# A change to a kernel

A Trainium2 kernel in Tile for eight cores. Each change is traced through the code before it is run; then its result is given, and at the end why.

## The inputs

From the reference program:

~~~python
D_MODEL = 1024
BATCH = 1
SEQ = 512
DEPTH = 1
HEAD_DIM = 64
N_RWKV_HEADS = 8
RWKV_WIDTH = N_RWKV_HEADS * HEAD_DIM
DECAY_LORA = 64
AAA_LORA = 64
GATE_LORA = 128
GN_EPS = 64e-5
N_Q_HEADS = 8
N_KV_HEADS = 2
Q_PER_KV = N_Q_HEADS // N_KV_HEADS
ATTN_WIDTH = N_Q_HEADS * HEAD_DIM
KV_WIDTH = N_KV_HEADS * HEAD_DIM
WINDOW = 128
BLOCK = 128
RWKV_COLS = 3 * RWKV_WIDTH + DECAY_LORA + AAA_LORA + GATE_LORA
ATTN_COLS = ATTN_WIDTH + 2 * KV_WIDTH
IN_COLS = RWKV_COLS + ATTN_COLS
MIX_WIDTH = RWKV_WIDTH + ATTN_WIDTH
D_FF = 2816
NORM_EPS = 1e-5
kernel_name = 'hymba_rwkv7_swa_sink_macaron'
_first_inputs = setup_float32
_narrow_inputs = setup_float32
~~~

The reference program's inputs, by name, type and shape, before any split over the cores:

~~~text
x: bfloat16 [1, 512, 1024]
norm_ffn1: bfloat16 [1, 1024]
ffn1_gate: bfloat16 [1, 1024, 2816]
ffn1_up: bfloat16 [1, 1024, 2816]
ffn1_down: bfloat16 [1, 2816, 1024]
norm_mix: bfloat16 [1, 1024]
w_in: bfloat16 [1, 1024, 2560]
b_in_attn: bfloat16 [1, 768]
rwkv_shift_mix: bfloat16 [1, 1792]
rwkv_w0: bfloat16 [1, 512]
rwkv_w2: bfloat16 [1, 64, 512]
rwkv_a0: bfloat16 [1, 512]
rwkv_a2: bfloat16 [1, 64, 512]
rwkv_g2: bfloat16 [1, 128, 512]
rwkv_k_k: bfloat16 [1, 512]
rwkv_k_a: bfloat16 [1, 512]
rwkv_r_k: bfloat16 [1, 8, 64]
rwkv_ln_w: bfloat16 [1, 512]
rwkv_ln_b: bfloat16 [1, 512]
attn_sinks: bfloat16 [1, 8]
w_out: bfloat16 [1, 1024, 1024]
norm_ffn2: bfloat16 [1, 1024]
ffn2_gate: bfloat16 [1, 1024, 2816]
ffn2_up: bfloat16 [1, 1024, 2816]
ffn2_down: bfloat16 [1, 2816, 1024]
norm_final: bfloat16 [1024]
~~~

## The kernel

This version passes the check below.

~~~python
import math
import concourse.bass as bass
from concourse import mybir
BF = mybir.dt.bfloat16
F32 = mybir.dt.float32
ACT = mybir.ActivationFunctionType
OP = mybir.AluOpType
ENG = mybir.EngineType
AX = mybir.AxisListType
GROUPS = [list(range(8))]
ALL = ("core_a", "core_b", "hbm")
NB = 4
G = 2
NG = NB // G
T = 128
EM = math.exp(-0.5)
def input_shard_spec():
    cols3 = (None, None, ALL)
    vec = (None, ALL)
    return {
        "ffn1_gate": cols3, "ffn1_up": cols3, "ffn1_down": (None, ALL, None),
        "ffn2_gate": cols3, "ffn2_up": cols3, "ffn2_down": (None, ALL, None),
        "w_out": cols3, "norm_mix": vec, "norm_ffn2": vec, "norm_final": (ALL,),
        "rwkv_w0": vec, "rwkv_a0": vec, "rwkv_k_k": vec, "rwkv_k_a": vec,
        "rwkv_ln_w": vec, "rwkv_ln_b": vec, "rwkv_r_k": (None, ALL, None),
        "rwkv_w2": cols3, "rwkv_a2": cols3, "rwkv_g2": cols3, "attn_sinks": vec,
    }
def kernel(tc, ins, outs):
    nc = tc.nc
    V, S, P, PE, SP = nc.vector, nc.scalar, nc.gpsimd, nc.tensor, nc.sync
    from contextlib import ExitStack
    with ExitStack() as ctx:
        cp = ctx.enter_context(tc.sbuf_pool(name="const", bufs=1))
        bp = ctx.enter_context(tc.sbuf_pool(name="blk", bufs=1))
        wp = ctx.enter_context(tc.sbuf_pool(name="work", bufs=2))
        pm = ctx.enter_context(tc.psum_pool(name="ps", bufs=8))
        def const(shape, dt, name):
            return cp.tile(shape, dt, name=name)
        def blk(shape, dt, name, b):
            return bp.tile(shape, dt, name=f"{name}{b}", tag=f"{name}{b}")
        def work(shape, dt, name):
            return wp.tile(shape, dt, name=name, tag=name)
        def one(shape, dt, name):
            return bp.tile(shape, dt, name=name, tag=name)
        def sm(shape=(128, 512), dt=F32):
            return pm.tile(list(shape), dt, name="ps", tag="ps")
        pid = SP.partition_id()
        warm = const([128, 512], BF, "warm")
        V.memset(warm[:], 1.0)
        tbl = const([128, 1], F32, "tbl")
        S.activation(out=tbl[:], in_=warm[:, 0:1], func=ACT.Tanh)
        def keep_warm(n, cols=512):
            ps = sm()
            for _i in range(n):
                PE.matmul(ps[:, 0:cols], lhsT=warm[:, 0:128], rhs=warm[:, 0:cols], start=True, stop=True)
        x_sb = [blk([128, 1024], BF, "x", b) for b in range(NB)]
        x_in = ins["x"][0]
        def load_x(b):
            SP.dma_start(out=x_sb[b][:], in_=x_in[b * T:(b + 1) * T, :])
        load_x(0)
        g1r = const([8, 128], BF, "g1r")
        SP.dma_start(out=g1r[:], in_=ins["norm_ffn1"][0].rearrange("(k p) -> k p", p=128))
        wg = [const([128, 8, 352], BF, f"wg{i}") for i in range(2)]
        wu = [const([128, 8, 352], BF, f"wu{i}") for i in range(2)]
        wd = [const([128, 3, 1024], BF, f"wd{i}") for i in range(2)]
        def load_ffn_gu(i, hs=(0, 1)):
            n = f"ffn{i + 1}"
            for h in hs:
                for w, src in ((wg, "_gate"), (wu, "_up")):
                    SP.dma_start(out=w[i][:, h * 4:h * 4 + 4, :],
                                 in_=ins[n + src][0, h * 512:(h + 1) * 512, :].rearrange("(k p) f -> p k f", p=128))
        def load_ffn_d(i):
            n = f"ffn{i + 1}"
            SP.dma_start(out=wd[i][:, 0:2, :], in_=ins[n + "_down"][0, 0:256, :].rearrange("(k p) d -> p k d", p=128))
            SP.dma_start(out=wd[i][0:96, 2, :], in_=ins[n + "_down"][0, 256:352, :])
        load_ffn_gu(0, (0,))
        load_x(1)
        load_ffn_gu(0, (1,))
        load_ffn_d(0)
        load_x(2)
        load_x(3)
        win = const([128, 8, 640], BF, "win")
        w_in = ins["w_in"][0].rearrange("(k p) c -> p k c", p=128)
        def win_load(dst, start, n):
            return SP.dma_start(out=win[:, :, dst:dst + n], in_=w_in[:, :, bass.ds(start, n)])
        def after(dma, inst, reason):
            tc.add_manual_dep(dma.ins, inst.ins.name, mybir.DependencyInfo(mybir.DependencyClass.Sync, mybir.DependencyReason.DATA), reason=reason)
        o64 = pid * 64
        kv64 = (pid // 4) * 64
        xs = const([128, NB, 128], BF, "xs")
        SP.dma_start(out=xs[:], in_=x_in[:, bass.ds(pid * 128, 128)].rearrange("(b p) d -> p b d", p=128))
        prm = const([128, 4], BF, "prm")
        SP.dma_start(out=prm[:, 0:1], in_=ins["norm_mix"][0].rearrange("(p o) -> p o", o=1))
        SP.dma_start(out=prm[:, 1:2], in_=ins["norm_ffn2"][0].rearrange("(p o) -> p o", o=1))
        SP.dma_start(out=prm[:, 2:3], in_=ins["attn_sinks"][0:1, :].broadcast_to([128, 1]))
        SP.dma_start(out=win[:, :, 384:640], in_=w_in[:, :, 1536:1792])
        for j in range(2):
            win_load(192 + 64 * j, o64 + 512 * j, 64)
        bc = const([128, 1088], BF, "bc")
        abias, mixrk, mix16, mixa = bc[:, 0:192], bc[:, 192:320], bc[:, 320:640], bc[:, 448:512]
        kkbc, kabc, rkbc, lnwb, lnbb, gfbc = (bc[:, 640 + 64 * j:704 + 64 * j + (64 if j == 5 else 0)] for j in range(6))
        lw = const([65, 2, 64], BF, "lw")
        TAs = [const([65, 2, G * T], BF, f"TA{g}") for g in range(NG)]
        g2 = const([128, 64], BF, "g2")
        bc_at = []
        def load_bc(n):
            for pos, src in bc_at[:n]:
                SP.dma_start(out=bc[:, pos:pos + src.shape[1]], in_=src.broadcast_to([128, src.shape[1]]))
            del bc_at[:n]
        def load_rest():
            after(win_load(320, o64 + 1024, 64), st["sent"], "these loads stay behind the first exchange")
            win_load(0, o64 + 1792, 64)
            mixv, bat = ins["rwkv_shift_mix"], ins["b_in_attn"]
            bc_src = [bat[0:1, bass.ds(o64, 64)], bat[0:1, bass.ds(kv64 + 512, 64)], bat[0:1, bass.ds(kv64 + 640, 64)]]
            bc_src += [mixv[0:1, bass.ds(o64, 64)], mixv[0:1, bass.ds(o64 + 512, 64)]]
            bc_src += [mixv[0:1, bass.ds(o64 + 1024, 64)], mixv[0:1, 1536:1792]]
            bc_src += [ins[n][0:1, :] for n in ("rwkv_k_k", "rwkv_k_a")] + [ins["rwkv_r_k"][0]]
            bc_src += [ins[n][0:1, :] for n in ("rwkv_ln_w", "rwkv_ln_b")] + [ins["norm_final"][:].rearrange("(o d) -> o d", o=1)]
            pos = 0
            for src in bc_src:
                bc_at.append((pos, src))
                pos += src.shape[1]
            bc_at.append(bc_at.pop(0))
            bc_at.append(bc_at.pop(0))
            bc_at.append(bc_at.pop(0))
            load_bc(4)
        def load_rest2():
            after(win_load(64, kv64 + 2304, 64), st["sent"], "these loads stay behind the second exchange")
            win_load(128, kv64 + 2432, 64)
            SP.dma_start(out=lw[0:64, 0, :], in_=ins["rwkv_w2"][0])
            SP.dma_start(out=lw[0:64, 1, :], in_=ins["rwkv_a2"][0])
            SP.dma_start(out=lw[64:65, 0, :], in_=ins["rwkv_w0"][0:1, :])
            SP.dma_start(out=lw[64:65, 1, :], in_=ins["rwkv_a0"][0:1, :])
            SP.dma_start(out=g2[:], in_=ins["rwkv_g2"][0])
            load_bc(9)
        wout = const([128, 8, 128], BF, "wout")
        def load_late():
            gate = SP.dma_start(out=wout[0:64, :, :], in_=ins["w_out"][0, 512:1024, :].rearrange("(r p) d -> p r d", p=64))
            after(gate, st["gate"], "weights of the later stages stay out of the way of the exchanges")
            SP.dma_start(out=wout[64:128, :, :], in_=ins["w_out"][0, 0:512, :].rearrange("(r p) d -> p r d", p=64))
            load_ffn_gu(1)
            load_ffn_d(1)
        def tri(ap, n, op, keep, fill, mult, step):
            P.memset(ap, keep)
            P.affine_select(out=ap, in_=ap, compare_op=op, fill=fill, base=0, pattern=[[step, n]], channel_multiplier=mult)
        id32 = const([128, 128], F32, "id32")
        tri(id32[:], 128, OP.not_equal, 0.0, 1.0, 1, -1)
        idb = const([128, 128], BF, "idb")
        V.tensor_copy(out=idb[:], in_=id32[:])
        g1c = const([128, 8], F32, "g1c")
        idq = const([128, 128], BF, "idq")
        V.tensor_scalar(out=idq[:], in0=id32[:], scalar1=0.25, scalar2=None, op0=OP.mult)
        red1k = const([128, 2], BF, "red1k")
        P.memset(red1k[:], 1.0 / 1024)
        onesb = const([128, 128], BF, "onesb")
        P.memset(onesb[:], 1.0)
        mh = const([128, 2], F32, "mh")
        P.memset(mh[:], -0.5)
        mask4 = const([128, 512], BF, "mask4")
        maskl = const([128, 128], BF, "maskl")
        amask = const([128, 4, 128], BF, "amask")
        shm32 = const([128, 128], F32, "shm32")
        shm = const([128, 128], BF, "shm")
        she32 = const([128, 128], F32, "she32")
        she = const([128, 128], BF, "she")
        half = const([128, 2], F32, "half")
        cums = const([128, 256], F32, "cums")
        pf32 = const([128, 4], F32, "pf32")
        sinkc = pf32[:, 2:3]
        def consts_1():
            pg1 = sm((128, 8), BF)
            PE.transpose(pg1[:], g1r[:], idb[0:8, 0:8])
            V.tensor_copy(out=g1c[:], in_=pg1[:])
        def consts_2():
            for g in range(NG):
                P.memset(TAs[g][64:65, :, :], 1.0)
            for i in range(4):
                tri(mask4[:, i * 128:(i + 1) * 128], 128, OP.is_gt if i % 2 == 0 else OP.is_ge, 1.0, 0.0, -1, 1)
            tri(maskl[:], 128, OP.is_gt, 1.0, 0.0, 1, -1)
            P.memset(amask[:, 0, :], -1e30)
            tri(amask[:, 1, :], 128, OP.is_ge, 0.0, -1e30, 1, -1)
            tri(amask[:, 2, :], 128, OP.is_gt, 0.0, -1e30, -1, 1)
            tri(amask[:, 3, :], 128, OP.is_ge, 0.0, -1e30, 1, -1)
            P.memset(shm32[:], 0.0)
            P.affine_select(out=shm32[:], in_=shm32[:], compare_op=OP.not_equal, fill=1.0, base=1, pattern=[[-1, 128]], channel_multiplier=1)
            P.affine_select(out=shm32[:], in_=shm32[:], compare_op=OP.not_equal, fill=-1.0, base=0, pattern=[[-1, 128]], channel_multiplier=1)
            P.memset(she32[:], 0.0)
            P.affine_select(out=she32[:], in_=she32[:], compare_op=OP.not_equal, fill=1.0, base=-127, pattern=[[-1, 128]], channel_multiplier=1)
            P.memset(half[:], 1.0)
            P.affine_select(out=half[:, 0:1], in_=half[:, 0:1], compare_op=OP.is_gt, fill=0.0, base=-63, pattern=[[0, 1]], channel_multiplier=1)
            P.affine_select(out=half[:, 1:2], in_=half[:, 1:2], compare_op=OP.is_ge, fill=0.0, base=63, pattern=[[0, 1]], channel_multiplier=-1)
        def consts_3():
            V.tensor_copy(out=shm[:], in_=shm32[:])
            V.tensor_copy(out=she[:], in_=she32[:])
            V.tensor_scalar(out=cums[:, 0:128], in0=mask4[:, 128:256], scalar1=half[:, 1:2], scalar2=None, op0=OP.subtract)
            V.tensor_scalar(out=cums[:, 128:256], in0=mask4[:, 0:128], scalar1=half[:, 1:2], scalar2=None, op0=OP.subtract)
            V.tensor_copy(out=pf32[:, 0:3], in_=prm[:, 0:3])
            V.tensor_scalar(out=pf32[:, 3:4], in0=prm[:, 2:3], scalar1=-1.0, scalar2=None, op0=OP.mult)
        st = {}
        def late_consts():
            ps = sm()
            PE.matmul(ps[:, 0:64], lhsT=onesb[:], rhs=g2[:], start=True, stop=True)
            V.tensor_scalar(out=g2s[:], in0=ps[:, 0:64], scalar1=0.5, scalar2=None, op0=OP.mult)
            P.tensor_scalar(out=nkk[:], in0=kkbc, scalar1=-1.0, scalar2=None, op0=OP.mult)
        g2s = const([128, 64], F32, "g2s")
        nkk = const([128, 64], F32, "nkk")
        def ffn(i, b, hT):
            pg, pu = sm(), sm()
            for k in range(8):
                PE.matmul(pg[:, 0:352], lhsT=hT[:, k, 0:T], rhs=wg[i][:, k, :], start=(k == 0), stop=(k == 7))
                PE.matmul(pu[:, 0:352], lhsT=hT[:, k, 0:T], rhs=wu[i][:, k, :], start=(k == 0), stop=(k == 7))
                if k % 2 == 1 and k < 7:
                    yield
            rs = st["rs", i, b][:]
            rr = work([128, 2], F32, "rr")
            V.tensor_scalar(out=rr[:, 0:1], in0=rs, scalar1=0.5, scalar2=None, op0=OP.mult)
            V.tensor_tensor(out=rr[:, 1:2], in0=rs, in1=rs, op=OP.mult)
            th = work([128, 352], F32, "th")
            S.activation(out=th[:], in_=pg[:, 0:352], func=ACT.Tanh, scale=rr[:, 0:1])
            t2 = work([128, 352], F32, "t2")
            V.scalar_tensor_tensor(out=t2[:], in0=th[:], scalar=1.0, in1=pg[:, 0:352], op0=OP.add, op1=OP.mult)
            act = work([128, 352], BF, "act")
            V.scalar_tensor_tensor(out=act[:], in0=pu[:, 0:352], scalar=rr[:, 1:2], in1=t2[:], op0=OP.mult, op1=OP.mult)
            yield
            pt = sm((128, 3, 128), BF)
            for j in range(3):
                n = 128 if j < 2 else 96
                PE.transpose(pt[0:n, j, :], act[:, j * 128:j * 128 + n], idb[:])
            aT = work([128, 3, T], BF, "aT")
            S.activation(out=aT[:, 0:2, :], in_=pt[:, 0:2, :], func=ACT.Copy)
            V.tensor_copy(out=aT[0:96, 2, :], in_=pt[0:96, 2, :])
            yield
            pd = work([128, 8, 128], BF, "pd")
            for h in range(2):
                ps = sm()
                for j in range(3):
                    n = 128 if j < 2 else 96
                    PE.matmul(ps[:], lhsT=aT[0:n, j, :], rhs=wd[i][0:n, j, h * 512:(h + 1) * 512], start=(j == 0), stop=(j == 2))
                dst = pd[:, h * 4:(h + 1) * 4, :]
                src = ps[:].rearrange("p (a t) -> p a t", a=4)
                if h == 0:
                    S.activation(out=dst, in_=src, func=ACT.Copy)
                else:
                    st["sent"] = V.tensor_copy(out=dst, in_=src)
            r = blk([128, 8, T], BF, "rv", b)
            with tc.collective(replica_groups=GROUPS, shared_outs=[r[:]], sems=1, stream=f"a2a{i}_{b}") as cc:
                inc = cc.remote_dma_broadcast_einops(r[:], pd[:], remote_sem=cc.sems[0], rearrange="R p S t -> S p R t")
                cc.wait_inc(cc.sems[0], inc, acquire=[r[:]])
            st["r", i, b] = r
            yield
        def gather(src, b, i, n):
            r = blk([128, 8, n], BF, f"ga{0 if i == 3 else i}_", b)
            with tc.collective(replica_groups=GROUPS, shared_outs=[r[:]], sems=1, stream=f"ag{i}_{b}") as cc:
                inc = cc.remote_dma_broadcast_einops(r[:], src[:], remote_sem=cc.sems[0], repeat="R p t -> S p R t")
                cc.wait_inc(cc.sems[0], inc, acquire=[r[:]])
            return r
        def rstd_of(recv):
            ss = work([128, 1], F32, "ss")
            V.tensor_reduce(out=ss[:], in_=recv[:, :, 128:129], axis=AX.XY, op=OP.add)
            r = work([128, 1], F32, "rstd")
            P.tensor_tensor(out=r[:], in0=ss[:], in1=mh[:, 0:1], op=OP.pow)
            return r
        def s_norm1(b):
            xb = x_sb[b]
            junk = work([128, 1024], BF, "xn")
            ssq = work([128, 1], F32, "ssq")
            S.activation(out=junk[:], in_=xb[:], func=ACT.Square, scale=1.0 / 32, accum_out=ssq[:])
            ms = work([128, 1], F32, "ms")
            V.tensor_scalar(out=ms[:], in0=ssq[:], scalar1=1e-5, scalar2=None, op0=OP.add)
            r = work([128, 1], F32, "rstd")
            P.tensor_tensor(out=r[:], in0=ms[:], in1=mh[:, 0:1], op=OP.pow)
            st["rs", 0, b] = r
            yield
        def s_ffn1(b):
            hT = work([128, 8, T], BF, "hT")
            for h in range(2):
                pt = sm((128, 4, 128), BF)
                for k in range(4):
                    PE.transpose(pt[:, k, :], x_sb[b][:, (h * 4 + k) * 128:(h * 4 + k + 1) * 128], idb[:])
                if h == 0:
                    V.tensor_tensor(out=hT[:, 0:4, :], in0=pt[:], in1=g1c[:, 0:4].unsqueeze(2).broadcast_to([128, 4, 128]), op=OP.mult)
                else:
                    for k in range(4):
                        S.activation(out=hT[:, 4 + k, :], in_=pt[:, k, :], func=ACT.Copy, scale=g1c[:, 4 + k:5 + k])
            yield
            yield from ffn(0, b, hT)
        def reduce_ag(ps, b, gcol, res_name, agi):
            sq = work([128, T], BF, "sq")
            S.activation(out=sq[:], in_=ps, func=ACT.Square)
            pl = blk([128, 130], BF, f"pl{agi}_", b)
            V.tensor_scalar(out=pl[:, 0:128], in0=ps, scalar1=pf32[:, gcol:gcol + 1], scalar2=None, op0=OP.mult)
            res = blk([128, T], BF, res_name, b)
            S.activation(out=res[:], in_=ps, func=ACT.Copy)
            st[res_name, b] = res
            return sq, pl
        def send_ag(sq, pl, b, agi):
            p2 = sm()
            PE.matmul(p2[:, 0:2], lhsT=sq[:], rhs=red1k[:], start=True, stop=True)
            st["gate"] = V.tensor_scalar(out=pl[:, 128:130], in0=p2[:, 0:2], scalar1=1e-5 / 8, scalar2=None, op0=OP.add)
            return gather(pl, b, agi, 130)
        def s_red1(b):
            r = st["r", 0, b]
            ps = sm()
            for k in range(8):
                PE.matmul(ps[:, 0:T], lhsT=r[:, k, :], rhs=idq[:], start=(k == 0), stop=False)
            PE.matmul(ps[:, 0:T], lhsT=xs[:, b, :], rhs=idb[:], start=False, stop=True)
            sq, pl = reduce_ag(ps[:, 0:T], b, 0, "x1", 0)
            yield
            st["x1g", b] = send_ag(sq, pl, b, 0)
            yield
        def s_inproj(b):
            g, j = divmod(b, G)
            if j == 0:
                st["p32", g] = blk([128, G, 384], F32, "p32_", g)
                st["p16", g] = blk([128, G, 320], BF, "p16_", g)
                pm32 = blk([128, G + 1, 192], F32, "pm32_", g)
                pm16 = blk([128, G + 1, 320], BF, "pm16_", g)
                if g == 0:
                    P.memset(pm32[:, 0, :], 0.0)
                    P.memset(pm16[:, 0, :], 0.0)
                else:
                    P.tensor_copy(out=pm32[:, 0, :], in_=st["pm", g - 1][0][:, G, :])
                    P.tensor_copy(out=pm16[:, 0, :], in_=st["pm", g - 1][1][:, G, :])
                st["pm", g] = pm32, pm16
            p32, p16 = st["p32", g], st["p16", g]
            pm32, pm16 = st["pm", g]
            recv = st["x1g", b]
            rs = rstd_of(recv)
            p1, p2 = sm(), sm()
            for k in range(8):
                PE.matmul(p2[:, 0:320], lhsT=recv[:, k, 0:T], rhs=win[:, k, 320:640], start=(k == 0), stop=(k == 7))
                PE.matmul(p1[:, 0:320], lhsT=recv[:, k, 0:T], rhs=win[:, k, 0:320], start=(k == 0), stop=(k == 7))
                if k % 2 == 1 and k < 7:
                    yield
            S.activation(out=p32[:, j, 0:320], in_=p1[:, 0:320], func=ACT.Copy, scale=rs[:])
            V.tensor_scalar(out=p16[:, j, :], in0=p2[:, 0:320], scalar1=rs[:], scalar2=None, op0=OP.mult)
            V.tensor_tensor(out=pm16[:, j + 1, :], in0=p16[:, j, :], in1=mix16, op=OP.mult)
            V.tensor_scalar(out=p32[:, j, 320:384], in0=p2[:, 128:192], scalar1=rs[:], scalar2=None, op0=OP.mult)
            V.tensor_tensor(out=pm32[:, j + 1, 128:192], in0=p32[:, j, 320:384], in1=mixa, op=OP.mult)
            V.tensor_tensor(out=pm32[:, j + 1, 0:128], in0=p32[:, j, 192:320], in1=mixrk, op=OP.mult)
            yield
        def rep(ap):
            return ap.unsqueeze(1).broadcast_to([128, G, ap.shape[1]])
        def v2(ap, n=64):
            return ap.rearrange("p (g c) -> p g c", c=n)
        def s_mix(g):
            def gw(shape, dt, name):
                return (work if name[:2] in ("Qn", "Xb", "Sc", "Sr") else one)(shape, dt, f"{name}g{g}")
            p32, p16 = st["p32", g], st["p16", g]
            GT_, C64 = G * T, G * 64
            R = range(G)
            pm32, pm16 = st["pm", g]
            pW, pG, pA, pS = sm(), sm(), sm(), sm()
            for j in R:
                o = pW[0:64, j * T:(j + 1) * T]
                PE.matmul(o, lhsT=p16[:, j, 64:128], rhs=idb[:], start=True, stop=False)
                PE.matmul(o, lhsT=pm16[:, j + 1, 64:128], rhs=shm[:], start=False, stop=False)
                PE.matmul(o[:, 0:1], lhsT=pm16[:, j, 64:128], rhs=she[:, 0:1], start=False, stop=True)
            for j in R:
                o = pG[:, j * T:(j + 1) * T]
                PE.matmul(o, lhsT=p16[:, j, 192:320], rhs=idb[:], start=True, stop=False)
                PE.matmul(o, lhsT=pm16[:, j + 1, 192:320], rhs=shm[:], start=False, stop=False)
                PE.matmul(o[:, 0:1], lhsT=pm16[:, j, 192:320], rhs=she[:, 0:1], start=False, stop=True)
            for j in R:
                o = pA[0:64, j * T:(j + 1) * T]
                PE.matmul(o, lhsT=p32[:, j, 320:384], rhs=id32[:], start=True, stop=False)
                PE.matmul(o, lhsT=pm32[:, j + 1, 128:192], rhs=shm32[:], start=False, stop=False)
                PE.matmul(o[:, 0:1], lhsT=pm32[:, j, 128:192], rhs=she32[:, 0:1], start=False, stop=True)
            TA = TAs[g]
            S.activation(out=TA[0:64, 0, :], in_=pW[0:64, 0:GT_], func=ACT.Tanh)
            Tg = gw([128, GT_], BF, "Tg")
            S.activation(out=Tg[:], in_=pG[:, 0:GT_], func=ACT.Tanh, scale=0.5)
            S.activation(out=TA[0:64, 1, :], in_=pA[0:64, 0:GT_], func=ACT.Copy)
            yield
            rk_ps = v2(pS[:, 0:GT_], 128)
            PE.matmul(rk_ps, lhsT=shm32[:], rhs=pm32[:, 1:G + 1, 0:128], start=True, stop=False)
            PE.matmul(rk_ps, lhsT=she32[:], rhs=pm32[:, 0:G, 0:128], start=False, stop=True)
            v_ps = v2(pS[:, GT_:GT_ + C64])
            PE.matmul(v_ps, lhsT=idb[:], rhs=p16[:, :, 0:64], start=True, stop=False)
            PE.matmul(v_ps, lhsT=shm[:], rhs=pm16[:, 1:G + 1, 0:64], start=False, stop=False)
            PE.matmul(v_ps, lhsT=she[:], rhs=pm16[:, 0:G, 0:64], start=False, stop=True)
            pz = sm()
            for w in range(2):
                for j in R:
                    o = j * 192 + w * 64
                    PE.matmul(pz[:, o:o + 64], lhsT=TA[:, w, j * T:(j + 1) * T], rhs=lw[:, w, :], start=True, stop=True)
            pz3 = v2(pz[:, 0:G * 192], 192)
            rkv = gw([128, G, 128], F32, "rkv")
            V.tensor_tensor(out=rkv[:], in0=rk_ps, in1=p32[:, :, 192:320], op=OP.add)
            r_, k_ = rkv[:, :, 0:64], rkv[:, :, 64:128]
            kraw = gw([128, G, 64], F32, "kraw")
            V.tensor_tensor(out=kraw[:], in0=k_, in1=rep(nkk[:]), op=OP.mult)
            tz = gw([128, G, 128], F32, "tz")
            S.activation(out=tz[:], in_=pz3[:, :, 0:128], func=ACT.Tanh, scale=0.5)
            ns = gw([128, G], F32, "ns")
            ksq = gw([128, 64], F32, "ksq")
            for j in R:
                S.activation(out=ksq[:], in_=kraw[:, j, :], func=ACT.Square, accum_out=ns[:, j:j + 1])
            ld = gw([128, G, 64], F32, "ld")
            V.tensor_scalar(out=ld[:], in0=tz[:, :, 0:64], scalar1=-0.5 * EM, scalar2=-0.5 * EM, op0=OP.mult, op1=OP.add)
            aa = gw([128, G, 64], F32, "aa")
            V.tensor_scalar(out=aa[:], in0=tz[:, :, 64:128], scalar1=0.5, scalar2=0.5, op0=OP.mult, op1=OP.add)
            ns1 = gw([128, G], F32, "ns1")
            V.tensor_scalar(out=ns1[:], in0=ns[:], scalar1=1e-24, scalar2=None, op0=OP.max)
            ns2 = gw([128, G], F32, "ns2")
            P.tensor_tensor(out=ns2[:], in0=ns1[:], in1=mh[:, 0:G], op=OP.pow)
            am = gw([128, G, 64], F32, "am")
            V.scalar_tensor_tensor(out=am[:], in0=aa[:], scalar=-1.0, in1=rep(kabc), op0=OP.add, op1=OP.mult)
            kp = gw([128, G, 64], F32, "kp")
            V.scalar_tensor_tensor(out=kp[:], in0=am[:], scalar=1.0, in1=k_, op0=OP.add, op1=OP.mult)
            yield
            pC = sm()
            PE.matmul(v2(pC[:, 0:C64]), lhsT=cums[:, 0:128], rhs=ld[:], start=True, stop=True)
            PE.matmul(v2(pC[:, C64:2 * C64]), lhsT=cums[:, 128:256], rhs=ld[:], start=True, stop=True)
            for j in R:
                o = 2 * C64 + 2 * j
                PE.matmul(pC[0:64, o:o + 2], lhsT=ld[:, j, :], rhs=half[:], start=True, stop=True)
                PE.matmul(pz[:, j * 192 + 128:j * 192 + 192], lhsT=Tg[:, j * T:(j + 1) * T], rhs=g2[:], start=True, stop=True)
            en = gw([128, C64], F32, "en")
            S.activation(out=en[:], in_=pC[:, 0:C64], func=ACT.Exp, scale=-1.0)
            ee = gw([128, 2 * C64], F32, "ee")
            S.activation(out=ee[:], in_=pC[:, 0:2 * C64], func=ACT.Exp)
            ei, ex, en = v2(ee[:, 0:C64]), v2(ee[:, C64:2 * C64]), v2(en[:])
            dec = blk([64, 2 * G], F32, "dec", g)
            S.activation(out=dec[:], in_=pC[0:64, 2 * C64:2 * C64 + 2 * G], func=ACT.Exp)
            Vt = gw([128, G, 64], BF, "Vt")
            S.activation(out=Vt[:], in_=v_ps, func=ACT.Copy)
            X0 = gw([128, G, 128], BF, "X0")
            F = gw([128, G, 3, 64], BF, "F")
            Fr = gw([128, G, 64], BF, "Fr")
            kk = gw([128, G, 64], F32, "kk")
            V.tensor_tensor(out=kk[:], in0=kraw[:], in1=ns2[:].unsqueeze(2).broadcast_to([128, G, 64]), op=OP.mult)
            aen = gw([128, G, 64], F32, "aen")
            V.tensor_tensor(out=aen[:], in0=aa[:], in1=en, op=OP.mult)
            V.tensor_tensor(out=F[:, :, 2, :], in0=kp[:], in1=en, op=OP.mult)
            V.scalar_tensor_tensor(out=F[:, :, 1, :], in0=kk[:], scalar=-1.0, in1=aen[:], op0=OP.mult, op1=OP.mult)
            V.tensor_tensor(out=X0[:, :, 0:64], in0=kk[:], in1=ex, op=OP.mult)
            P.tensor_tensor(out=Fr[:], in0=r_, in1=ei, op=OP.mult)
            yield
            FTs, PMs, Qs = [], [], []
            pFs = [sm((64, 512), BF) for j in R]
            for j in R:
                PE.transpose(pFs[j][:, 256:384], F[:, j, 1, :], idb[:])
                PE.transpose(pFs[j][:, 384:512], F[:, j, 2, :], idb[:])
                PE.transpose(pFs[j][:, 0:128], X0[:, j, 0:64], idb[:])
                PE.transpose(pFs[j][:, 128:256], Fr[:, j, :], idb[:])
            for j in R:
                FT = gw([64, 512], BF, f"FT{j}")
                if j % 2 == 0:
                    V.tensor_copy(out=FT[:], in_=pFs[j][:])
                else:
                    S.activation(out=FT[:], in_=pFs[j][:], func=ACT.Copy)
                FTs.append(FT)
            yield
            pl, pmv = sm(), sm()
            for j in R:
                FT = FTs[j]
                ar, bh, kh = FT[:, 0:256], FT[:, 256:384], FT[:, 384:512]
                pa = sm()
                PE.matmul(pa[:, 256:512], lhsT=kh, rhs=ar, start=True, stop=True)
                PE.matmul(pa[:, 0:256], lhsT=bh, rhs=ar, start=True, stop=True)
                PE.matmul(pl[:, j * 128:(j + 1) * 128], lhsT=FT[:, 0:128], rhs=bh, start=True, stop=True)
                PM = gw([128, 512], BF, f"PM{j}")
                V.tensor_tensor(out=PM[:], in0=pa[:], in1=mask4[:], op=OP.mult)
                PMs.append(PM)
            Q = gw([128, G, 128], BF, "Q0")
            V.tensor_tensor(out=Q[:], in0=v2(pl[:, 0:GT_], 128), in1=rep(maskl[:]), op=OP.mult)
            rkk = gw([128, G, 64], F32, "rkk")
            P.tensor_tensor(out=rkk[:], in0=r_, in1=rep(rkbc), op=OP.mult)
            rkp = gw([128, G, 64], F32, "rkp")
            P.tensor_tensor(out=rkp[:], in0=rkk[:], in1=kp[:], op=OP.mult)
            yield
            for j in R:
                PE.matmul(pmv[:, j * 64:(j + 1) * 64], lhsT=PMs[j][:, 256:384], rhs=Vt[:, j, :], start=True, stop=True)
            S.activation(out=X0[:, :, 64:128], in_=v2(pmv[:, 0:C64]), func=ACT.Copy)
            px = sm()
            pxs = [px[:, j * 128:(j + 1) * 128] for j in R]
            qt = [PMs[j][:, 0:128] for j in R]
            qq = [Q[:, j, :] for j in R]
            Xb = [X0[:, j, :] for j in R]
            for i in range(7):
                pqs = [sm() for j in R] if i < 6 else []
                for j in R:
                    if i < 6:
                        PE.matmul(pqs[j][:, 0:128], lhsT=qq[j], rhs=qt[j], start=True, stop=True)
                        if i < 5:
                            PE.matmul(pqs[j][:, 128:256], lhsT=qt[j], rhs=qq[j], start=True, stop=True)
                    if i > 0:
                        PE.matmul(pxs[j], lhsT=qt[j], rhs=Xb[j], start=False, stop=True, skip_group_check=True)
                if i == 0:
                    PE.matmul(v2(px[:, 0:GT_], 128), lhsT=idb[:], rhs=X0[:], start=True, stop=True)
                    for j in R:
                        PE.matmul(pxs[j], lhsT=qt[j], rhs=Xb[j], start=False, stop=True, skip_group_check=True)
                if i < 6:
                    n = 256 if i < 5 else 128
                    for j in R:
                        Qn = gw([128, 256], BF, f"Qn{j}")
                        S.activation(out=Qn[:, 0:n], in_=pqs[j][:, 0:n], func=ACT.Copy)
                        qt[j], qq[j] = Qn[:, 0:128], Qn[:, 128:256]
                X = gw([128, G, 128], BF, "Xb")
                V.tensor_copy(out=X[:], in_=v2(px[:, 0:GT_], 128))
                Xb = [X[:, j, :] for j in R]
                if i == 0:
                    bns = gw([128, G], F32, "bns")
                    V.tensor_reduce(out=bns[:], in_=rkp[:], axis=AX.X, op=OP.add)
                    bon = gw([128, G, 64], F32, "bon")
                    P.tensor_tensor(out=bon[:], in0=Vt[:], in1=bns[:].unsqueeze(2).broadcast_to([128, G, 64]), op=OP.mult)
                    bon2 = gw([128, G, 64], F32, "bon2")
                    P.tensor_tensor(out=bon2[:], in0=bon[:], in1=rep(lnbb), op=OP.add)
                    g_ = gw([128, G, 64], F32, "g_")
                    V.scalar_tensor_tensor(out=g_[:], in0=pz3[:, :, 128:192], scalar=0.5, in1=rep(g2s[:]), op0=OP.mult, op1=OP.add)
                    gA = gw([128, G, 64], F32, "gA")
                    P.tensor_tensor(out=gA[:], in0=g_[:], in1=rep(lnwb), op=OP.mult)
                    gB = gw([128, G, 64], F32, "gB")
                    P.tensor_tensor(out=gB[:], in0=g_[:], in1=bon2[:], op=OP.mult)
                yield
            pre, pg = sm(), sm()
            Re = gw([64, G, T], BF, "Re")
            GT = gw([64, G, 64], BF, "GT")
            for j in R:
                o = pg[0:64, j * 64:(j + 1) * 64]
                PE.matmul(o, lhsT=Xb[j][:, 0:64], rhs=F[:, j, 1, :], start=True, stop=False)
                PE.matmul(o, lhsT=idb[0:64, 0:64], rhs=idb[0:64, 0:64], start=False, stop=True)
            S.activation(out=GT[:], in_=v2(pg[0:64, 0:C64]), func=ACT.Copy)
            for j in R:
                o = pre[0:64, j * T:(j + 1) * T]
                PE.matmul(o, lhsT=Xb[j][:, 0:64], rhs=PMs[j][:, 128:256], start=True, stop=False)
                PE.matmul(o, lhsT=idb[0:64, 0:64], rhs=FTs[j][:, 128:256], start=False, stop=True)
            S.activation(out=Re[:], in_=v2(pre[0:64, 0:GT_], 128), func=ACT.Copy)
            if g > 0:
                Sc = gw([64, 64], BF, "Sc")
                V.tensor_scalar(out=Sc[:], in0=st["Sraw"][:], scalar1=dec[:, 1:2], scalar2=None, op0=OP.mult)
            yield
            def fin(j):
                on, vr = st["gn", g, j]
                V.scalar_tensor_tensor(out=st["mt", g][:, j, 64:128], in0=on[:], scalar=vr[:], in1=gB[:, j, :], op0=OP.mult, op1=OP.add)
            for j in R:
                c = g * G + j
                W2 = Xb[j][:, 64:128]
                if c < NB - 1:
                    u = sm()
                    PE.matmul(u[0:64, 0:64], lhsT=F[:, j, 1, :], rhs=W2, start=True, stop=False)
                    PE.matmul(u[0:64, 0:64], lhsT=F[:, j, 2, :], rhs=Vt[:, j, :], start=False, stop=(c == 0))
                    if c > 0:
                        PE.matmul(u[0:64, 0:64], lhsT=GT[:, j, :], rhs=Sc[:], start=False, stop=True)
                po = sm()
                PE.matmul(po[:, 0:64], lhsT=PMs[j][:, 128:256], rhs=W2, start=True, stop=False)
                PE.matmul(po[:, 0:64], lhsT=PMs[j][:, 384:512], rhs=Vt[:, j, :], start=False, stop=(c == 0))
                if c > 0:
                    PE.matmul(po[:, 0:64], lhsT=Re[:, j, :], rhs=Sc[:], start=False, stop=True)
                if j < G - 1:
                    Sc = gw([64, 64], BF, "Sc")
                    V.tensor_scalar(out=Sc[:], in0=u[0:64, 0:64], scalar1=dec[:, 2 * j:2 * j + 1], scalar2=dec[:, 2 * j + 3:2 * j + 4],
                                    op0=OP.mult, op1=OP.mult)
                elif c < NB - 1:
                    Sraw = gw([64, 64], F32, "Sraw")
                    V.tensor_scalar(out=Sraw[:], in0=u[0:64, 0:64], scalar1=dec[:, 2 * j:2 * j + 1], scalar2=None, op0=OP.mult)
                    st["Sraw"] = Sraw
                bst = gw([128, 6], F32, f"bst{j}")
                V.bn_stats(out=bst[:], in_=po[:, 0:64])
                mv = gw([128, 4], F32, f"mv{j}")
                V.bn_aggr(out=mv[:, 0:2], in_=bst[:])
                ve = gw([128, 2], F32, f"ve{j}")
                V.tensor_scalar(out=ve[:, 0:1], in0=mv[:, 1:2], scalar1=64e-5, scalar2=None, op0=OP.add)
                vr = gw([128, 1], F32, f"vr{j}")
                P.tensor_tensor(out=vr[:], in0=ve[:, 0:1], in1=mh[:, 0:1], op=OP.pow)
                on = gw([128, 64], F32, f"on{j}")
                V.scalar_tensor_tensor(out=on[:], in0=po[:, 0:64], scalar=mv[:, 0:1], in1=gA[:, j, :], op0=OP.subtract, op1=OP.mult)
                if j > 0:
                    fin(j - 1)
                st["gn", g, j] = on, vr
                yield
            fin(G - 1)
            yield
            pt = sm((128, GT_), BF)
            for j in R:
                PE.transpose(pt[:, j * T:(j + 1) * T], st["mt", g][:, j, :], idb[:])
            mixed = blk([128, GT_], BF, "mixed", g)
            S.activation(out=mixed[:], in_=pt[:], func=ACT.Copy)
            st["mx", g] = gather(mixed, g, 1, GT_)
            yield
        def s_attn(g):
            def gw(shape, dt, name):
                return one(shape, dt, f"{name}g{g}")
            R = range(G)
            qkv = blk([128, G, 192], BF, "qkv", g)
            st["mt", g] = gw([128, G, 128], BF, "mt")
            P.tensor_tensor(out=qkv[:], in0=st["p32", g][:, :, 0:192], in1=rep(abias), op=OP.add)
            yield
            pt = sm((64, G, 256), BF)
            for j in R:
                PE.transpose(pt[:, j, 0:128], qkv[:, j, 0:64], idb[:])
                PE.transpose(pt[:, j, 128:256], qkv[:, j, 64:128], idb[:])
            qk = blk([64, G, 256], BF, "qk", g)
            V.tensor_copy(out=qk[:], in_=pt[:])
            yield
            keys = [qk[:, j, 128:256] for j in R]
            vals = [qkv[:, j, 128:192] for j in R]
            pk, pv = st["lastkv"] if g > 0 else (keys[0], vals[0])
            st["lastkv"] = keys[-1], vals[-1]
            am2 = amask[:].rearrange("p (g a) k -> p g (a k)", g=2)
            scs, m1s = [], []
            for j in R:
                ps = sm()
                PE.matmul(ps[:, 0:256], lhsT=idb[:], rhs=am2[:, 0 if g + j == 0 else 1, :], start=True, stop=False)
                PE.matmul(ps[:, 0:128], lhsT=qk[:, j, 0:128], rhs=keys[j - 1] if j > 0 else pk, start=False, stop=False)
                PE.matmul(ps[:, 128:256], lhsT=qk[:, j, 0:128], rhs=keys[j], start=False, stop=True)
                m0 = gw([128, 2], F32, f"m0{j}")
                V.tensor_reduce(out=m0[:, 0:1], in_=ps[:, 0:256], axis=AX.X, op=OP.max)
                V.tensor_scalar(out=m0[:, 1:2], in0=m0[:, 0:1], scalar1=-0.125, scalar2=pf32[:, 3:4], op0=OP.mult, op1=OP.min)
                scs.append(ps)
                m1s.append(m0[:, 1:2])
                yield
            pr = gw([128, G, 256], BF, "pr")
            dns = []
            for j in R:
                dn = gw([128, 4], F32, f"dn{j}")
                S.activation(out=pr[:, j, :], in_=scs[j][:, 0:256], func=ACT.Exp, bias=m1s[j], scale=0.125, accum_out=dn[:, 0:1])
                S.activation(out=dn[:, 1:2], in_=m1s[j], func=ACT.Exp, bias=sinkc)
                dns.append(dn)
                yield
            pt2 = sm((128, G, 256), BF)
            for j in R:
                PE.transpose(pt2[:, j, 0:128], pr[:, j, 0:128], idb[:])
                PE.transpose(pt2[:, j, 128:256], pr[:, j, 128:256], idb[:])
            pT = gw([128, G, 256], BF, "pT")
            S.activation(out=pT[:], in_=pt2[:], func=ACT.Copy)
            for j in R:
                V.tensor_tensor(out=dns[j][:, 2:3], in0=dns[j][:, 0:1], in1=dns[j][:, 1:2], op=OP.add)
                V.reciprocal(dns[j][:, 3:4], dns[j][:, 2:3])
            yield
            for j in R:
                pov = sm()
                PE.matmul(pov[:, 0:64], lhsT=pT[:, j, 0:128], rhs=vals[j - 1] if j > 0 else pv, start=True, stop=False)
                PE.matmul(pov[:, 0:64], lhsT=pT[:, j, 128:256], rhs=vals[j], start=False, stop=True)
                V.tensor_scalar(out=st["mt", g][:, j, 0:64], in0=pov[:, 0:64], scalar1=dns[j][:, 3:4], scalar2=None, op0=OP.mult)
            yield
        def s_wout(g):
            r = st["mx", g]
            ps = sm()
            for k in range(8):
                PE.matmul(ps[:, 0:G * T], lhsT=wout[:, k, :], rhs=r[:, k, :], start=(k == 0), stop=False)
            for j in range(G):
                PE.matmul(ps[:, j * T:(j + 1) * T], lhsT=idb[:], rhs=st["x1", g * G + j][:], start=False, stop=(j == G - 1))
            sp = [reduce_ag(ps[:, j * T:(j + 1) * T], g * G + j, 1, "x2", 2) for j in range(G)]
            yield
            for j in range(G):
                st["x2g", g * G + j] = send_ag(*sp[j], g * G + j, 2)
            yield
        def s_ffn2(b):
            recv = st["x2g", b]
            st["rs", 1, b] = rstd_of(recv)
            yield from ffn(1, b, recv)
        def s_red2(b):
            r = st["r", 1, b]
            ps = sm()
            for k in range(8):
                PE.matmul(ps[:, 0:128], lhsT=idq[:], rhs=r[:, k, :], start=(k == 0), stop=False)
            PE.matmul(ps[:, 0:128], lhsT=st["x2", b][:], rhs=idb[:], start=False, stop=True)
            pl = blk([128, 130], BF, "pl3_", b)
            junk = work([128, 128], BF, "junk3")
            sf = work([128, 1], F32, "sf")
            S.activation(out=junk[:], in_=ps[:, 0:128], func=ACT.Square, scale=1.0 / 32, accum_out=sf[:])
            V.tensor_tensor(out=pl[:, 0:128], in0=ps[:, 0:128], in1=gfbc, op=OP.mult)
            V.tensor_scalar(out=pl[:, 128:130], in0=sf[:].broadcast_to([128, 2]), scalar1=1e-5 / 8, scalar2=None, op0=OP.add)
            st["fin", b] = gather(pl, b, 3, 130)
            yield
        def s_final(b):
            recv = st["fin", b]
            r = rstd_of(recv)
            o = wp.tile([128, 8, 128], BF, name="osb", tag="xn")
            V.tensor_scalar(out=o[:], in0=recv[:, :, 0:128], scalar1=r[:], scalar2=None, op0=OP.mult)
            SP.dma_start(out=outs[0][0, b * T:(b + 1) * T, :].rearrange("t (r d) -> t r d", r=8), in_=o[:])
            yield
        fns = dict(n=s_norm1, f=s_ffn1, r=s_red1, p=s_inproj, m=s_mix, a=s_attn, w=s_wout, g=s_ffn2, s=s_red2, o=s_final)
        live = {}
        calls = dict(E=load_rest, H=load_rest2, L=load_late, C=late_consts, A=consts_1, B=consts_2, D=consts_3)
        def run(order):
            for tok in order.split():
                if tok[0] == "W":
                    keep_warm(int(tok[1:]))
                    continue
                if tok in calls:
                    calls[tok]()
                    continue
                name, _, n = tok.partition("*")
                if name not in live:
                    live[name] = fns[name[0]](int(name[1:]))
                for _i in range(int(n) if n else 99):
                    try:
                        next(live[name])
                    except StopIteration:
                        break
        with tc.manual_schedule(engines={ENG.PE, ENG.Pool, ENG.DVE, ENG.Activation, ENG.SP}):
            run("""
                W6 A B f0*1 n0 f0*2 f1*1 n1 f0*2 f1*2 f0*1 f1*2 f0 E f1*1 f2*1 f1 H n2 f2*2 D r0*1 f3*1 f2*1 r0 f2*1 n3 r1*1 f3*1 r1 f3*1 f2*1 f3*1 f2
                f3*1 p0*3 f3*1 p0 f3 r2*1 p1*2 r2 p1 C r3*1 m0*1 r3 a0*1 m0*1 p2*2 a0*1 m0*1 a0*1 p2 L m0*1 a0*1 p3*1 m0*1 a0*1 p3*2 a0*1 p3 m0*1 a1*1
                m1*1 a0*1 m0*1 m1*1 a0 m0*1 m1*1 W2 m0*1 W1 m1*1 m0*1 W1 m1*1 m0*1 W1 m1*1 a1*1 m0*1 W1 m1*1 a1*1 m0*1 W1 m1*1 a1*1 m0*1 m1*1 a1*1 m0*1 m1*1 a1*1 m0*1 m1*1 a1*1 m0 m1*1 a1
                m1*1 m1*1 m1*1 w0*1 m1*1 m1 w0 W7 w1*1 g0*1 w1 g0*3 g1*2 g0*1 g1*2 g0
                W1 g1*1 W1 g1 g2*4 s0 g3*2 g2*1 s1 g3*2 g2 o0 g3*1 W1 g3 o1 s2 W2 s3 o2 o3
""")
~~~

## The check

Each version is built for the chip and then run in the instruction-level simulator with its race detector on. The run must end, and the outputs must be finite and agree with the reference within bounds. A version can fail by a data race, a semaphore race, a deadlock, NaN or inf, wrong values, a read of memory that it has not written, or a refusal by the build. The simulator fills memory that was never written with NaN and refuses most reads of bytes that still belong to an earlier tile. Tile gives a tile its slot at its first write; tiles of one tag take their slots in the order in which the code first writes them, while other ready work may be reordered; a deadlock over slots is found when the kernel is built. The race detector takes semaphore waits and drains, with what follows from them, as order. Queue order serves between TensorE's matmuls and transposes, except in the row-tile case below; on another engine it does not order a compute instruction's write after an earlier compute instruction's read, whatever the distance. It also counts as data races, when nothing orders them, two engines on one PSUM bank and 32-partition quadrant, reads included; two matmuls from different row tiles of one tiling mode into one bank and quadrant; and two Pool instructions in which different Q7 cores both read or both write the same 16 partitions, the cores being counted from each operand's start partition. A wait on an engine's compute instruction covers its earlier compute instructions. Most reads of SBUF or PSUM bytes last written under another tensor's name are refused, padding included.

## Change 1, to the kernel above

~~~diff
--- before.py
+++ after.py
@@ -405,9 +405,9 @@
             ns2 = gw([128, G], F32, "ns2")
             P.tensor_tensor(out=ns2[:], in0=ns1[:], in1=mh[:, 0:G], op=OP.pow)
             am = gw([128, G, 64], F32, "am")
-            V.scalar_tensor_tensor(out=am[:], in0=aa[:], scalar=-1.0, in1=rep(kabc), op0=OP.add, op1=OP.mult)
+            P.scalar_tensor_tensor(out=am[:], in0=aa[:], scalar=-1.0, in1=rep(kabc), op0=OP.add, op1=OP.mult)
             kp = gw([128, G, 64], F32, "kp")
-            V.scalar_tensor_tensor(out=kp[:], in0=am[:], scalar=1.0, in1=k_, op0=OP.add, op1=OP.mult)
+            P.scalar_tensor_tensor(out=kp[:], in0=am[:], scalar=1.0, in1=k_, op0=OP.add, op1=OP.mult)
             yield
             pC = sm()
             PE.matmul(v2(pC[:, 0:C64]), lhsT=cums[:, 0:128], rhs=ld[:], start=True, stop=True)
~~~

### Trace

1. There is one hunk, in `s_mix(g)`, second segment. Line one moves `am = (aa - 1) * kabc` from VectorE to Pool. Line two moves `kp = (am + 1) * k_` likewise. Buffers touched are `aag{g}`, `amg{g}`, `kpg{g}` and `rkvg{g}`, plus columns of the constant `bc`. No PSUM bank, tag, shape, index or written semaphore changes.

2. Is every operand reachable by Pool, which has no PSUM port? `aa` comes from `gw([128, G, 64], F32, "aa")`, hence `one` in pool `blk`, which is SBUF. `am` and `kp` are the same kind. `k_` is `rkv[:, :, 64:128]`, and `rkv` is also `gw`. The PSUM source `rk_ps` was consumed by the earlier `V.tensor_tensor(out=rkv[:], in0=rk_ps, ...)`. `kabc` is `bc[:, 704:768]`, SBUF. No PSUM operand reaches Pool.

3. Are the shapes and patterns legal? `rep(kabc)` is [128, 2, 64] with a zero step on the middle dimension. `aa` and `am` are [128, 2, 64] F32. `k_` is [128, 2, 64] with row step 128. All start at partition 0, cover 128 partitions and take partitions from dim 0. Mixed F32/BF16 inputs with such a broadcast already run on Pool in `P.tensor_tensor(out=rkk[:], in0=r_, in1=rep(rkbc), op=OP.mult)`. That settles the patterns, not the opcode.

4. Is the two-operator form accepted on Pool? Every other `scalar_tensor_tensor` here is on V; Pool is seen only with `memset`, `affine_select`, `tensor_scalar`, `tensor_copy` and `tensor_tensor`. The Trainium skill's GPSIMD reference does not say whether this opcode is available. Its operators, `add` and `mult`, are ordinary arithmetic and the scalars are immediates. No printed line forbids it, so a build refusal remains a residual risk.

5. Who writes the inputs first? `kabc` is the eighth of the original `bc_src` entries (position 704). After three rotations the list starts at `mixv o64`; entries mix, mix, mix, mix load in `load_bc(4)`, and `load_bc(9)` takes the other nine, including `rwkv_k_a`. Token `H` runs before `m0*1`, so the bytes are written. `aa` is written by V just above, and `rkv` at the segment start. Tile records these V-to-Pool and DMA-to-Pool dependencies and emits the waits.

6. Pool to Pool: `kp` reads `am`, written by the preceding Pool instruction. Core k writes partitions 16k to 16k+15 of `am` and reads the same ones, since both operands start at partition 0. The cross-core stale read needs a different core's partitions, which is absent. A RAW dependency on tile `am` is also tracked by Tile.

7. Consumers of `kp`: `V.tensor_tensor(out=F[:, :, 2, :], in0=kp[:], in1=en, ...)` was a same-engine read and is now cross-engine; Tile derives its wait from tile access history. `P.tensor_tensor(out=rkp[:], in0=rkk[:], in1=kp[:], ...)` becomes same-engine, with matching partitions. Both read after the write in code order.

8. Can the manual order form a cycle? Pool for g=0 runs `ns2`, `am`, `kp`, then `Fr`. `ns2` waits on V's `ns1`; `am` waits on V's `aa`, issued before `ns1`; `kp` waits on `rkv`, earlier still. V next runs `kk` (waits `ns2`), `aen`, then `F[..2..]` (waits `kp`). No V instruction ahead of those Pool inputs needs `am` or `kp`. Interleaved `a0` and `p2` pieces add Pool or V work between segments, but each depends on code already issued, so edges point backwards only.

9. Slots: does reuse of `am` or `kp` need a release now held by Pool? Tags carry `g{g}`, bufs=1, and `s_mix` runs once for g=0 and once for g=1. Tags `amg0` and `amg1` are each written once. No middle trip reuses them, and space is unchanged.

10. Port contention: V with two SBUF inputs beside Pool reads shares the port pair. The SBUF page describes exclusive blocking until the other instruction ends, a delay rather than a fault. SP issues the `dma_start` calls, so SWDGE starvation does not enter for them.

11. Values: g=0 and g=1 both compute the same two fp32-result expressions. The skill's Pool text says ordinary elementwise work computes in fp32, so any change is at rounding level.

12. Weighing: no race, cycle or unwritten read emerged. The riskiest new access is V's read of `kp` for `F[:, :, 2, :]`, closed by Tile's tracking of `P.scalar_tensor_tensor(out=kp[:], ...)`. The forecast is a pass, with the opcode's acceptance on Pool in step 4 as the one open doubt, which would show as a build refusal.

Verdict before the run: it passes the check (chance of passing: 69 in 100).

### Result

The version was refused by the build.

~~~text
ValueError: I-777: Engine Pool is invalid for TensorScalarPtr instruction. Must be DVE. A scalar_tensor_tensor runs only on the Vector engine (DVE), and the compiler refuses the program. Use nc.vector.scalar_tensor_tensor
~~~

## Trying a fix

Step 4 left this open as a possible refusal. The message says that `scalar_tensor_tensor` runs only on DVE: `Engine Pool is invalid for TensorScalarPtr`. Both changed lines, for `am` and `kp`, have the form. A repair must keep both products on Pool in forms the kernel already runs there.

~~~diff
--- before.py
+++ after.py
@@ -406,7 +406,9 @@
             P.tensor_tensor(out=ns2[:], in0=ns1[:], in1=mh[:, 0:G], op=OP.pow)
             am = gw([128, G, 64], F32, "am")
-            P.scalar_tensor_tensor(out=am[:], in0=aa[:], scalar=-1.0, in1=rep(kabc), op0=OP.add, op1=OP.mult)
+            P.tensor_scalar(out=am[:], in0=aa[:], scalar1=-1.0, scalar2=None, op0=OP.add)
             kp = gw([128, G, 64], F32, "kp")
-            P.scalar_tensor_tensor(out=kp[:], in0=am[:], scalar=1.0, in1=k_, op0=OP.add, op1=OP.mult)
+            P.tensor_tensor(out=kp[:], in0=am[:], in1=rep(kabc), op=OP.mult)
+            P.tensor_scalar(out=am[:], in0=kp[:], scalar1=1.0, scalar2=None, op0=OP.add)
+            P.tensor_tensor(out=kp[:], in0=am[:], in1=k_, op=OP.mult)
             yield
             pC = sm()
~~~

`P.tensor_scalar` with an immediate and `P.tensor_tensor` already run on Pool, for `nkk` and `rkk`. Each new instruction after the first reads the result of the one before, so the dependency that orders the read also orders the rewrite of `am` and `kp`. All operands start at partition 0, no tile is added, and the only later readers are of `kp`, after its last write. The remaining risk is a fault that the refusal hid, which is small. Chance of passing: 93 in 100.

The patched version passed the check.

The run confirms that the build accepts both products on Pool as `tensor_scalar` and `tensor_tensor`, and that order and values hold under the check; the patched version was not run on a chip. The patch cures the fault and keeps what the change set out to do. It gives up the fused form: two instructions become four. The patch is one hunk, and its two replacements were tested together only. Of its four instructions the first reads `aa`; each of the other three reads the result of the one before. No other Pool line uses the refused form.

## Why change 1 failed

The rule attaches to the opcode together with its engine, so SBUF operands and immediate scalars do not help. It comes from the message. Before the change both calls stood on `V`, where the form is legal; each also has a plain two-instruction equivalent.

On a chip. The build refuses this version, so no program exists and nothing reaches a chip.

The trace in hindsight. Step 4 reached the right place and then left it open. It listed the forms that Pool is seen to run and noted that every other `scalar_tensor_tensor` is on V, but closed on "No printed line forbids it". The missing rule was treated as near permission, and step 12 forecast a pass with only a residual doubt. That pattern in the code was a warning, though not a proof, and it also pointed to a safe form: `nkk` and `rkk` show `tensor_scalar` and `tensor_tensor` on Pool, the two forms that the patched version uses.

Step 5 also miscounts. `rwkv_k_a` is the ninth entry of `bc_src`, after three bias entries, four mix entries and `rwkv_k_k`. Position 704 and the 4 + 9 = 13 loads are right, so its conclusion stands.

To carry over. When a change moves an instruction from VectorE to Pool, check that Pool accepts that exact opcode as well as its operands. By this message, `scalar_tensor_tensor` is refused on Pool even with SBUF operands and immediate scalars; where its operators are `add` and `mult`, as here, splitting it into `tensor_scalar` and `tensor_tensor` keeps the work there.
